# Hand-over from the FFN up-projection to the down-projection: PSUM bank allocation, order of the first down-projection matmuls, and convolution stages of the last up group

A Trainium2 kernel in Tile, reviewed for correctness before it was run.

## The reference

~~~python
import jax, jax.numpy as jnp
from jax import lax
import numpy as np
D_MODEL = 2048
BATCH = 1
SEQ = 256
DEPTH = 1
D_MIX = D_MODEL
CONV_W = D_MIX // 2
CONV_GROUPS = 16
GLA_HEADS = 4
GLA_DV = D_MIX - CONV_W
HEAD_V = GLA_DV // GLA_HEADS
GLA_DK = GLA_DV // 2
HEAD_K = GLA_DK // GLA_HEADS
GATE_RANK = 16
GATE_TAU = 16
CHUNK = 64
CONV_K = 3
D_FF = 5632
EPS = 1e-6
D_IN = 3 * CONV_W + 2 * GLA_DK + 2 * GLA_DV + GATE_RANK
kernel_name = "hybrid_conv_gla_convffn_adaln"
def rmsnorm(x, w):
    x32 = x.astype(jnp.float32)
    y = x32 * lax.rsqrt(jnp.mean(x32 * x32, axis=-1, keepdims=True) + EPS)
    return (y * w.astype(jnp.float32)).astype(x.dtype)
def causal_dwconv3(u, w):
    s = u.shape[1]
    up = jnp.pad(u, ((0, 0), (CONV_K - 1, 0), (0, 0)))
    return up[:, :s] * w[0] + up[:, 1:s + 1] * w[1] + up[:, 2:] * w[2]
def gla_chunked(q, k, v, log_a):
    bsz, s, h, dk = q.shape
    dv = v.shape[-1]
    nc = s // CHUNK
    def to_chunks(t):
        return t.reshape(bsz, nc, CHUNK, h, t.shape[-1]).transpose(1, 0, 3, 2, 4).astype(jnp.float32)
    mask = jnp.tril(jnp.ones((CHUNK, CHUNK), dtype=bool))[None, None, :, :, None]
    def step(state, inp):
        qc, kc, vc, gc = inp
        b = jnp.cumsum(gc, axis=2)
        diff = b[:, :, :, None, :] - b[:, :, None, :, :]
        decay = jnp.exp(jnp.where(mask, diff, -jnp.inf))
        scores = jnp.einsum('bhid,bhjd,bhijd->bhij', qc, kc, decay)
        o = jnp.einsum('bhij,bhje->bhie', scores, vc) + jnp.einsum('bhid,bhde->bhie', qc * jnp.exp(b), state)
        b_last = b[:, :, -1:, :]
        state = jnp.exp(b_last[:, :, 0, :])[..., None] * state + jnp.einsum(
            'bhjd,bhje->bhde', kc * jnp.exp(b_last - b), vc)
        return state, o
    state0 = jnp.zeros((bsz, h, dk, dv), jnp.float32)
    _, o = lax.scan(step, state0, (to_chunks(q), to_chunks(k), to_chunks(v), to_chunks(log_a)))
    return o.transpose(1, 0, 3, 2, 4).reshape(bsz, s, h, dv)
def hybrid_mixer(h, w_in, conv_w, gate_w2, gate_b, gla_norm_w, w_out):
    bsz, s, _ = h.shape
    proj = h @ w_in
    splits = np.cumsum([CONV_W, CONV_W, CONV_W, GLA_DK, GLA_DK, GLA_DV, GLA_DV])
    cb, cc, cx, q, k, v, r, a_lr = jnp.split(proj, splits, axis=-1)
    y_conv = cb * causal_dwconv3(cc * cx, conv_w)
    log_a = jax.nn.log_sigmoid((a_lr @ gate_w2 + gate_b).astype(jnp.float32)) / GATE_TAU
    q = q.reshape(bsz, s, GLA_HEADS, HEAD_K) * (HEAD_K ** -0.5)
    k = k.reshape(bsz, s, GLA_HEADS, HEAD_K)
    v = v.reshape(bsz, s, GLA_HEADS, HEAD_V)
    log_a = log_a.reshape(bsz, s, GLA_HEADS, HEAD_K)
    o = gla_chunked(q, k, v, log_a).astype(h.dtype)
    o = rmsnorm(o, gla_norm_w) * jax.nn.silu(r.reshape(bsz, s, GLA_HEADS, HEAD_V))
    y_gla = o.reshape(bsz, s, GLA_DV)
    return jnp.concatenate([y_conv, y_gla], axis=-1) @ w_out
def conv_ffn(h, w_up, ffn_conv_w, w_down):
    u = causal_dwconv3(h @ w_up, ffn_conv_w)
    g, val = jnp.split(u, 2, axis=-1)
    return (jax.nn.silu(g) * val) @ w_down
def setup_inputs(seed: int = 0) -> dict:
    key = jax.random.key(seed)
    ks = jax.random.split(key, 20)
    n = jax.random.normal
    f = jnp.float32
    L = DEPTH
    return {
        "x": n(ks[0], (BATCH, SEQ, D_MODEL), f),
        "c": n(ks[1], (BATCH, D_MODEL), f),
        "w_mod": n(ks[2], (L, D_MODEL, 6 * D_MODEL), f) * (0.5 * D_MODEL ** -0.5),
        "b_mod": 0.01 * n(ks[3], (L, 6 * D_MODEL), f),
        "mix_pre_w": 1.0 + 0.05 * n(ks[4], (L, D_MODEL), f),
        "mix_post_w": 1.0 + 0.05 * n(ks[5], (L, D_MODEL), f),
        "w_in": n(ks[6], (L, D_MODEL, D_IN), f) * D_MODEL ** -0.5,
        "conv_w": n(ks[7], (L, CONV_K, CONV_W), f) * CONV_K ** -0.5,
        "gate_w2": n(ks[8], (L, GATE_RANK, GLA_DK), f) * GATE_RANK ** -0.5,
        "gate_b": 0.01 * n(ks[9], (L, GLA_DK), f),
        "gla_norm_w": 1.0 + 0.05 * n(ks[10], (L, HEAD_V), f),
        "w_out": n(ks[11], (L, D_MIX, D_MODEL), f) * D_MIX ** -0.5,
        "ffn_pre_w": 1.0 + 0.05 * n(ks[12], (L, D_MODEL), f),
        "ffn_post_w": 1.0 + 0.05 * n(ks[13], (L, D_MODEL), f),
        "w_up": n(ks[14], (L, D_MODEL, 2 * D_FF), f) * D_MODEL ** -0.5,
        "ffn_conv_w": n(ks[15], (L, CONV_K, 2 * D_FF), f) * CONV_K ** -0.5,
        "w_down": n(ks[16], (L, D_FF, D_MODEL), f) * D_FF ** -0.5,
    }
def reference(x, c, w_mod, b_mod, mix_pre_w, mix_post_w, w_in, conv_w, gate_w2, gate_b, gla_norm_w,
              w_out, ffn_pre_w, ffn_post_w, w_up, ffn_conv_w, w_down):
    c_act = jax.nn.silu(c)
    for l in range(DEPTH):
        mod = (c_act @ w_mod[l] + b_mod[l])[:, None, :]
        sh_m, sc_m, g_m, sh_f, sc_f, g_f = jnp.split(mod, 6, axis=-1)
        h = rmsnorm(x, mix_pre_w[l]) * (1 + sc_m) + sh_m
        y = hybrid_mixer(h, w_in[l], conv_w[l], gate_w2[l], gate_b[l], gla_norm_w[l], w_out[l])
        x = x + g_m * rmsnorm(y, mix_post_w[l])
        h = rmsnorm(x, ffn_pre_w[l]) * (1 + sc_f) + sh_f
        y = conv_ffn(h, w_up[l], ffn_conv_w[l], w_down[l])
        x = x + g_f * rmsnorm(y, ffn_post_w[l])
    return x
_drawn_inputs = setup_inputs
def setup_inputs(seed=0):
    import zlib
    import numpy as np
    out = dict(_drawn_inputs(seed))
    spreads = {}
    factors = {'b_mod': 3.431,
     'mix_post_w': 3.486,
     'gate_b': 8.0,
     'gla_norm_w': 7.809,
     'ffn_pre_w': 2.985,
     'ffn_post_w': 3.92}
    for name, (base, spread) in spreads.items():
        noise = np.random.default_rng([zlib.crc32(name.encode()), seed]).standard_normal(out[name].shape)
        drawn = base * np.exp(spread * noise) if base else spread * noise
        out[name] = __import__('jax').numpy.asarray(drawn.astype(out[name].dtype))
    for name, factor in factors.items():
        out[name] = (out[name] * factor).astype(out[name].dtype)
    return out
~~~

## The kernel before

This version deadlocked:

~~~text
DeadlockException: Deadlock detected!
Tile wh_1089_9874 (needed by I-9876, InstTensorCopy from kernel.py::87) is waiting for a slot of tag 'wh' of pool 'wts' (bufs=3); all of that tag's slots are held by wh_1069_9733, wh_1073_9790, wh_1085_9837.
Tile wl_1086_9838 (needed by I-9840, InstTensorTensor from kernel.py::88) is waiting for a slot of tag 'wl' of pool 'wts' (bufs=2); all of that tag's slots are held by wl_1070_9734, wl_1074_9791.
Tile ps_1081_9800 (needed by I-9820, InstMatmult from kernel.py::528) is waiting for a slot of tag 'ps' of pool 'psp' (bufs=8); all of that tag's slots are held by ps_1059_9559, ps_1060_9560, ps_1075_9794, ps_1076_9795, ps_1077_9796, ps_1078_9797, ps_1079_9798, ps_1080_9799.
Tile raw_1099_9968 (needed by I-9969, InstDMACopy from kernel.py::631) is waiting for a slot of tag 'raw' of pool 'wts' (bufs=4); all of that tag's slots are held by raw_1084_9835, raw_1088_9872, raw_1091_9903, raw_1095_9936.
If the tiles on a line above must be live at the same time, raise bufs= for their tag or give some of them another tag.
  line 815, in kernel: build(nc, None, arrays)
  line 805, in build: with _tile.TileContext(nc, **(tc_args or {})) as tc:
~~~

~~~python
from contextlib import ExitStack
import concourse.bass as bass
from concourse import mybir
from concourse._compat import with_exitstack
F32 = mybir.dt.float32
F32R = mybir.dt.float32r
BF16 = mybir.dt.bfloat16
U8 = mybir.dt.uint8
AF = mybir.ActivationFunctionType
ALU = mybir.AluOpType
AX = mybir.AxisListType
P = 128
D = 2048
T = 256
KT = D // P
DFF = 5632
EPS = 1e-6
NMIX = 48
HEADS = 4
TAU = 16.0
QS = 128.0 ** -0.5
CHUNKS = (2, 4, 5, 5)
NMASK = 6
NBIG = 29
NRAW = 4
NHI = 3
NLO = 2
NHF = 2
class Unit:
    def __init__(self, prep, mm, fin=()):
        self.prep, self.mm, self.fin = prep, mm, fin
        self.early, self.pre, self.mid, self.late = [], [], [], []
def spread(steps, units):
    places = [p for u in units for p in (u.early, u.mid)]
    for i, f in enumerate(steps):
        places[i * len(places) // len(steps)].append(f)
def drive(units):
    due = {}
    units[0].prep()
    for i, u in enumerate(units):
        for f in u.early:
            f()
        if i + 1 < len(units):
            units[i + 1].prep()
        for f in u.pre:
            f()
        u.mm()
        for f in u.mid:
            f()
        for f in due.pop(i, ()):
            f()
        for f in u.late:
            f()
        for lag, f in enumerate(u.fin):
            due.setdefault(i + 1 + lag, []).append(f)
    for i in sorted(due):
        for f in due[i]:
            f()
@with_exitstack
def layer_kernel(ctx: ExitStack, tc, x, c, w_mod, b_mod, mix_pre_w, mix_post_w, w_in, conv_w, gate_w2, gate_b,
                 gla_norm_w, w_out, ffn_pre_w, ffn_post_w, w_up, ffn_conv_w, w_down, ident_in, masks_in, out):
    nc = tc.nc
    x, out = x[0], out[0]
    w_mod, w_in, w_out, w_up, w_down = w_mod[0], w_in[0], w_out[0], w_up[0], w_down[0]
    const = ctx.enter_context(tc.tile_pool(name="const", bufs=1))
    small = ctx.enter_context(tc.tile_pool(name="small", bufs=1))
    big = ctx.enter_context(tc.tile_pool(name="big", bufs=NBIG))
    wts = ctx.enter_context(tc.tile_pool(name="wts", bufs=2))
    psp = ctx.enter_context(tc.tile_pool(name="psp", bufs=8, space=bass.MemoryType.PSUM))
    uid = [0]
    def nm(s):
        uid[0] += 1
        return f"{s}_{uid[0]}"
    def slot(shape, dt=F32):
        return big.tile(shape, dt, tag="big", name=nm("big"))
    def bank(shape):
        return psp.tile(shape, F32, tag="ps", name=nm("ps"))
    def col(n, name, dt=F32):
        return const.tile([P, n], dt, tag=name, name=name)
    def raw_tile(shape):
        return wts.tile(shape, F32, tag="raw", name=nm("raw"), bufs=NRAW)
    def stt(o, a, s, b, op0=ALU.mult, op1=ALU.add):
        nc.vector.scalar_tensor_tensor(o, a, s, b, op0=op0, op1=op1)
    def split(raw, shape):
        hi = wts.tile(shape, F32R, tag="wh", name=nm("wh"), bufs=NHI)
        lo = wts.tile(shape, F32R, tag="wl", name=nm("wl"), bufs=NLO)
        nc.scalar.copy(hi, raw)
        nc.vector.tensor_sub(lo, raw, hi.bitcast(F32))
        return hi, lo
    c_sb = col(KT, "c_sb")
    nc.scalar.dma_start(c_sb, c.rearrange("b (p j) -> p (b j)", j=KT))
    c_act = col(KT, "c_act")
    nc.scalar.activation(c_act, c_sb, AF.Silu)
    ident = col(P, "ident")
    nc.scalar.dma_start(ident, ident_in)
    ones = col(P, "ones")
    nc.gpsimd.memset(ones, 1.0)
    eps_t = col(1, "eps_t")
    nc.gpsimd.memset(eps_t, EPS)
    xs = [[slot([P, 1024]) for _ in range(2)] for _ in range(2)]
    NSV = 58
    sv_r = const.tile([NSV, P], F32, tag="sv_r", name="sv_r")
    sv = col(NSV, "sv")
    def small_columns():
        ps = bank([P, NSV])
        nc.tensor.transpose(ps, sv_r, ident[:NSV, :NSV])
        nc.vector.tensor_copy(sv, ps)
    pre_c, fpre_c = sv[:, 0:16], sv[:, 16:32]
    def conv_c(k, o):
        return sv[:, 32 + k * 8 + o:33 + k * 8 + o]
    fcw = const.tile([P, 3, 88], F32, tag="fcw", name="fcw")
    def load_fcw():
        fr = slot([88, 3, P])
        nc.gpsimd.dma_start(fr, ffn_conv_w.rearrange("l k (o p) -> (l o) k p", p=P))
        ps = bank([P, 3, 88])
        for k in range(3):
            nc.tensor.transpose(ps[:, k, :], fr[:, k, :], ident[:88, :88])
        nc.scalar.copy(fcw, ps)
    alr_w = const.tile([P, KT, 16], F32, tag="alr_w", name="alr_w")
    gw = const.tile([17, 512], F32, tag="gw", name="gw")
    def load_small():
        nc.gpsimd.dma_start(sv_r[0:16, :], mix_pre_w.rearrange("l (o p) -> (l o) p", p=P))
        nc.gpsimd.dma_start(sv_r[16:32, :], ffn_pre_w.rearrange("l (o p) -> (l o) p", p=P))
        nc.gpsimd.dma_start(sv_r[32:56, :], conv_w.rearrange("l k (o p) -> (l k o) p", p=P))
        nc.gpsimd.dma_start(sv_r[56:58, :], gla_norm_w.rearrange("l (o p) -> (l o) p", p=P))
        nc.gpsimd.dma_start(alr_w, w_in[:, 6144:6160].rearrange("(k p) n -> p k n", p=P))
    def load_gate():
        nc.gpsimd.dma_start(gw[0:16, :], gate_w2[0])
        nc.gpsimd.dma_start(gw[16:17, :], gate_b)
    def load_x(t):
        for h in range(2):
            nc.sync.dma_start(xs[t][h], x[t * P:(t + 1) * P, h * 1024:(h + 1) * 1024])
    masks = const.tile([P, NMASK, P], U8, tag="masks", name="masks")
    def load_masks():
        masks_f = slot([P, NMASK, P])
        nc.gpsimd.dma_start(masks_f, masks_in)
        nc.vector.tensor_copy(masks, masks_f)
    reset = col(T, "reset")
    nc.gpsimd.memset(reset, 1.0)
    for i in range(4):
        nc.gpsimd.memset(reset[:, i * 64:i * 64 + 1], 0.0)
    w_mod_v = w_mod.rearrange("(p j) (s n) -> p j s n", j=KT, s=6)
    b_mod_v = b_mod.rearrange("l (s n) -> l s n", s=6)
    def mod_pair(s0, a, w, nj):
        m = 2 if w <= 512 else 1
        accs = []
        for s in range(s0, s0 + 2, m):
            acc = slot([P, m, w])
            nc.gpsimd.memset(acc, 0.0)
            nc.gpsimd.dma_start(acc[0:1, :, :], b_mod_v[:, s:s + m, a:a + w])
            accs.append(acc)
        cur = {}
        def step(j):
            if j % nj == 0:
                cur["r"] = raw_tile([P, nj, 2, w])
                if nj == 1:
                    nc.sync.dma_start(cur["r"][:, 0, :, :], w_mod_v[:, j, s0:s0 + 2, a:a + w])
                else:
                    for s in range(2):
                        nc.sync.dma_start(cur["r"][:, :, s, :], w_mod_v[:, j:j + nj, s0 + s, a:a + w])
            for i, acc in enumerate(accs):
                stt(acc, cur["r"][:, j % nj, i * m:(i + 1) * m, :], c_act[:, j:j + 1], acc)
        return [accs[s // m][:, s % m, :] for s in range(2)], [lambda j=j: step(j) for j in range(KT)]
    def mod_wide(s0, n, a):
        w = 2048 // n
        accs, steps = [], []
        cur = {}
        def start():
            for h in range(2):
                acc = slot([P, 1024])
                c0 = h * 1024 if n == 1 else 0
                nc.gpsimd.memset(acc, 0.0)
                nc.gpsimd.dma_start(acc[0:1, :], b_mod_v[:, s0 + (h if n == 2 else 0), a + c0:a + c0 + 1024])
                accs.append(acc)
        def step(j, h):
            if h == 0:
                if j == 0:
                    start()
                cur["r"] = raw_tile([P, n, w])
                nc.sync.dma_start(cur["r"], w_mod_v[:, j, s0:s0 + n, a:a + w])
            r = cur["r"].rearrange("p s n -> p (s n)")
            stt(accs[h], r[:, h * 1024:(h + 1) * 1024], c_act[:, j:j + 1], accs[h])
        return accs, [lambda j=j, h=h: step(j, h) for j in range(KT) for h in range(2)]
    def mod_columns(accs, n, pre, tagname):
        ash = const.tile([P, 2 * n], F32, tag=tagname, name=nm("ash"))
        pss = []
        def products():
            for s in range(2):
                for i in range(n):
                    if i % 4 == 0:
                        pss.append((s, i, min(4, n - i), bank([P, 4, P])))
                    nc.tensor.matmul(pss[-1][3][:, i % 4, :], accs[s][:, i * P:(i + 1) * P], ones,
                                     start=True, stop=True)
        def columns():
            for s, i, m, ps in pss:
                d = ash[:, s * n + i:s * n + i + m]
                if s == 0:
                    nc.vector.tensor_copy(d, ps[:, :m, 0])
                else:
                    stt(d, ps[:, :m, 0], 1.0, pre[:, i:i + m], ALU.add, ALU.mult)
        return ash, products, columns
    def mod_rows(accs, post):
        res = []
        for h in range(2):
            g = slot([P, 1024])
            nc.gpsimd.dma_start(g, post[:, h * 1024:(h + 1) * 1024].rearrange("a n -> (a n)").partition_broadcast(P))
            for q in range(2):
                ps = bank([P, 512])
                s = slice(q * 512, (q + 1) * 512)
                nc.tensor.matmul(ps, ones, accs[h][:, s], start=True, stop=True)
                nc.vector.tensor_mul(g[:, s], ps, g[:, s])
            res.append(g)
        return res
    def rstd_of(ss, n, name):
        s1 = small.tile([P, 1], F32, tag=name + "s", name=nm(name))
        nc.vector.tensor_reduce(s1, ss[:, :n], AX.X, ALU.add)
        r = small.tile([P, 1], F32, tag=name + "r", name=nm(name))
        nc.scalar.activation(r, s1, AF.Sqrt, bias=eps_t, scale=1.0 / D)
        nc.vector.reciprocal(r, r)
        return r
    def warm_sqrt():
        w = small.tile([P, 1], F32, tag="warm", name=nm("warm"))
        nc.scalar.activation(w, eps_t, AF.Sqrt)
    def square_sum(src, dst):
        jk = wts.tile([P, 1024], BF16, tag="junk", name=nm("junk"), bufs=1)
        nc.scalar.activation(jk[:, :src.shape[-1]], src, AF.Square, accum_out=dst)
    def norm_diag(t, name):
        ss = small.tile([P, 2], F32, tag=name + "ss", name=nm(name))
        for h in range(2):
            square_sum(xs[t][h], ss[:, h:h + 1])
        r = rstd_of(ss, 2, name)
        dg = small.tile([P, P], F32, tag=name + "d", name=nm(name))
        nc.vector.tensor_scalar_mul(dg, ident, r)
        return dg
    def modulate(diags, kts, ash, n, base, hts, hf=None, each=None):
        ps = bank([P, 2, T])
        keep = hf is not None
        if not keep:
            hf = wts.tile([P, 2, T], F32, tag="hf", name=nm("hf"), bufs=NHF)
        m = len(kts)
        for i, k in enumerate(kts):
            for t in range(2):
                nc.tensor.matmul(ps[:, i, t * P:(t + 1) * P],
                                 xs[t][k // 8][:, (k % 8) * P:(k % 8 + 1) * P], diags[t], start=True, stop=True)
        for i, k in enumerate(kts):
            b = k - base
            nc.scalar.activation(hf[:, i, :], ps[:, i, :], AF.Identity,
                                 bias=ash[:, b:b + 1], scale=ash[:, n + b:n + b + 1])
            if each:
                each(k, hf[:, i, :])
        if keep:
            return
        j, i0 = kts[0] // 2, kts[0] % 2
        if j not in hts:
            hts[j] = slot([P, 2, 2, T], F32R)
        act_split(hts[j][:, i0:i0 + m, :, :], hf[:, :m, :])
    def act_split(dst, src):
        nc.scalar.copy(dst[:, :, 0, :], src)
        nc.vector.tensor_sub(dst[:, :, 1, :], src, dst[:, :, 0, :].bitcast(F32))
    def pairs(a, b):
        res = []
        while a < b:
            e = min(b, a - a % 2 + 2)
            res.append(tuple(range(a, e)))
            a = e
        return res
    bounds = [0]
    for n in CHUNKS:
        bounds.append(bounds[-1] + n)
    names = ("cb0", "cb1", "cc0", "cc1", "cx0", "cx1", "q", "k", "v0", "v1", "r0", "r1")
    proj = {}
    alr = const.tile([17, T], F32, tag="alr", name="alr")
    nc.gpsimd.memset(alr, 1.0)
    hts = {}
    hf0 = slot([P, CHUNKS[0], T])
    def evac(ci, pair, ps):
        name = names[pair // 2]
        if name not in proj:
            proj[name] = slot([P, 4, T])
        dst = proj[name][:, (pair % 2) * 2:(pair % 2) * 2 + 2, :]
        if ci == 0:
            nc.scalar.activation(dst, ps, AF.Copy, scale=QS if name == "q" else 1.0)
        elif name == "q":
            stt(dst, ps, QS, dst)
        else:
            nc.vector.tensor_add(dst, dst, ps)
    def modulate_chunk(ci, ash):
        k0, k1 = bounds[ci], bounds[ci + 1]
        ps = bank([P, T])
        def gate_part(k, hf):
            nc.tensor.matmul(ps[:16, :], alr_w[:, k, :], hf, start=(k == k0), stop=(k == k1 - 1))
        for kts in pairs(k0, k1):
            modulate(dg1, kts, ash, CHUNKS[ci], k0, hts, hf=hf0 if ci == 0 else None, each=gate_part)
        if ci == 0:
            nc.vector.tensor_copy(alr[:16, :], ps[:16, :])
        else:
            nc.vector.tensor_add(alr[:16, :], alr[:16, :], ps[:16, :])
    def in_units(ci):
        k0, n = bounds[ci], CHUNKS[ci]
        if n <= 4:
            groups = [tuple(range(g, g + 4)) for g in list(range(24, 48, 4)) + list(range(0, 24, 4))]
        else:
            groups = [tuple(range(g, g + 3)) for g in (24, 27, 30, 33)] + [(36, 37), (38, 39)]
            for o, m in ((0, 3), (3, 3), (6, 2)):
                groups += [tuple(range(g + o, g + o + m)) for g in (8, 16, 0)]
            groups += [(40, 41, 42), (43, 44, 45), (46, 47)]
        banks = {}
        def unit(tiles):
            m = len(tiles)
            cur = {}
            def prep():
                r = raw_tile([P, n, m * P])
                nc.sync.dma_start(r, w_in[k0 * P:(k0 + n) * P, tiles[0] * P:(tiles[-1] + 1) * P]
                                  .rearrange("(k p) n -> p k n", p=P))
                cur["w"] = (r,) if ci == 0 else split(r, [P, n, m * P])
            def mm():
                w = cur["w"]
                for o, nt in enumerate(tiles):
                    if nt // 2 not in banks:
                        banks[nt // 2] = bank([P, 2, T])
                    ps = banks[nt // 2][:, nt % 2, :]
                    cs = slice(o * P, (o + 1) * P)
                    for kk in range(n):
                        k = k0 + kk
                        st, sp = kk == 0, kk == n - 1
                        if ci == 0:
                            nc.tensor.matmul(ps, w[0][:, kk, cs], hf0[:, kk, :], start=st, stop=sp)
                        else:
                            ht = hts[k // 2]
                            nc.tensor.matmul(ps, w[0][:, kk, cs], ht[:, k % 2, 0, :], start=st, stop=False)
                            nc.tensor.matmul(ps, w[0][:, kk, cs], ht[:, k % 2, 1, :], start=False, stop=False)
                            nc.tensor.matmul(ps, w[1][:, kk, cs], ht[:, k % 2, 0, :], start=False, stop=sp)
            def fin():
                for nt in tiles:
                    if nt % 2 == 1:
                        evac(ci, nt // 2, banks[nt // 2])
            return Unit(prep, mm, [fin])
        return [unit(g) for g in groups]
    mts = {}
    def conv_pair(i):
        s = slice((i % 2) * 2, (i % 2) * 2 + 2)
        def first():
            cb, cc, cx = (proj[n + str(i // 2)][:, s, :] for n in ("cb", "cc", "cx"))
            nc.vector.tensor_mul(cc, cc, cx)
            for j in range(2):
                nc.vector.tensor_scalar_mul(cx[:, j, :], cc[:, j, :], conv_c(2, 2 * i + j))
            for tap, d in ((1, 1), (0, 2)):
                for j in range(2):
                    stt(cx[:, j, d:], cc[:, j, :T - d], conv_c(tap, 2 * i + j), cx[:, j, d:])
            nc.vector.tensor_mul(cb, cb, cx)
            mts[i] = slot([P, 2, 2, T], F32R)
            nc.scalar.copy(mts[i][:, :, 0, :], cb)
        def second():
            cb = proj["cb" + str(i // 2)][:, s, :]
            nc.vector.tensor_sub(mts[i][:, :, 1, :], cb, mts[i][:, :, 0, :].bitcast(F32))
        return first, second
    gla = {}
    flat = lambda a: a.rearrange("p h t -> p (h t)")
    halves = lambda a, w: flat(a).rearrange("p (n a w) -> p n a w", a=2, w=w)
    def gla_gate0():
        b = gla["b"] = slot([P, HEADS, T])
        gla["qk"] = [(slot([P, HEADS, T]), slot([P, HEADS, T])) for _ in range(2)]
        qb, kb = gla["qk"][0]
        pss = []
        for hh in range(2):
            ps = bank([P, 2, T])
            for i in range(2):
                h = hh * 2 + i
                nc.tensor.matmul(ps[:, i, :], gw[:, h * P:(h + 1) * P], alr, start=True, stop=True)
            pss.append(ps)
        gla["z"] = pss
    def gla_gate1():
        qb, kb = gla["qk"][0]
        for hh, ps in enumerate(gla["z"]):
            nc.scalar.activation(qb[:, hh * 2:hh * 2 + 2, :], ps, AF.Abs)
        nc.scalar.activation(kb, qb, AF.Exp, scale=-1.0)
        nc.scalar.activation(qb, kb, AF.Ln, bias=ones[:, 0:1])
    def gla_gate2():
        b, (qb, kb) = gla["b"], gla["qk"][0]
        for hh, ps in enumerate(gla["z"]):
            hs = slice(hh * 2, hh * 2 + 2)
            stt(kb[:, hs, :], ps, 0.0, qb[:, hs, :], ALU.min, ALU.subtract)
        for h in range(HEADS):
            nc.vector.tensor_tensor_scan(b[:, h, :], reset, kb[:, h, :], 0.0, ALU.mult, ALU.add)
        q2, k2 = gla["qk"][1]
        nc.gpsimd.memset(q2, 0.0)
        nc.gpsimd.memset(k2, 0.0)
    def gla_v(t):
        v = gla.setdefault("v", {})
        v[t] = slot([P, 1024])
        for g in range(2):
            ps = bank([P, 4, P])
            for i in range(4):
                nc.tensor.transpose(ps[:, i, :], proj[f"v{g}"][:, i, t * P:(t + 1) * P], ident)
            nc.scalar.copy(v[t][:, g * 512:(g + 1) * 512], ps)
    def gla_s():
        sa = slot([P, 2, HEADS, P])
        gla["s"] = [sa[:, 0, :, :], slot([P, HEADS, P]), sa[:, 1, :, :]]
        nc.gpsimd.memset(sa, 0.0)
    def gla_scores(kb, qb, jt, it):
        ps = bank([P, HEADS, P])
        for h in range(HEADS):
            nc.tensor.matmul(ps[:, h, :], kb[:, h, jt * P:(jt + 1) * P], qb[:, h, it * P:(it + 1) * P],
                             start=True, stop=True)
        return ps
    def mask_of(i):
        return masks[:, i:i + 1, :].to_broadcast([P, HEADS, P])
    def gla_level(lv):
        w = 1 << max(lv, 0)
        pss = []
        def tensors():
            return (gla["b"], *gla["qk"][lv % 2], proj["q"], proj["k"])
        def diff():
            b, qb, kb, q, k = tensors()
            if lv < 6:
                v3 = lambda a: flat(a).rearrange("p (n m) -> p n m", m=2 * w)
                r = halves(b, w)[:, :, 0, w - 1:w].to_broadcast([P, 512 // w, 2 * w])
                nc.vector.tensor_sub(v3(qb), v3(b), r)
            elif lv == 6:
                bl, kl = halves(b, w), halves(kb, w)
                r = bl[:, :, 0, w - 1:w].to_broadcast([P, 8, w])
                nc.vector.tensor_sub(kl[:, :, 0, :], bl[:, :, 0, :], r)
            else:
                r0, r1, r2 = (b[:, :, i:i + 1].to_broadcast([P, HEADS, 64]) for i in (63, 127, 191))
                nc.vector.tensor_sub(kb[:, :, 64:128], b[:, :, 64:128], r1)
                nc.vector.tensor_sub(kb[:, :, 0:64], b[:, :, 0:64], r0)
                nc.vector.tensor_sub(kb[:, :, 0:64], kb[:, :, 0:64], r1)
                nc.vector.tensor_add(qb[:, :, 192:256], b[:, :, 192:256], r2)
        def decay():
            b, qb, kb, q, k = tensors()
            if lv < 6:
                nc.scalar.activation(halves(kb, w)[:, :, 0, :], halves(qb, w)[:, :, 0, :], AF.Exp, scale=-1.0 / TAU)
                nc.scalar.activation(halves(qb, w)[:, :, 1, :], halves(qb, w)[:, :, 1, :], AF.Exp, scale=1.0 / TAU)
            elif lv == 6:
                kl = halves(kb, w)[:, :, 0, :]
                nc.scalar.activation(kl, kl, AF.Exp, scale=-1.0 / TAU)
                nc.scalar.activation(halves(qb, w)[:, :, 1, :], halves(b, w)[:, :, 1, :], AF.Exp, scale=1.0 / TAU)
            else:
                nc.scalar.activation(kb[:, :, 0:128], kb[:, :, 0:128], AF.Exp, scale=-1.0 / TAU)
                nc.scalar.activation(qb[:, :, 128:192], b[:, :, 128:192], AF.Exp, scale=1.0 / TAU)
                nc.scalar.activation(qb[:, :, 192:256], qb[:, :, 192:256], AF.Exp, scale=1.0 / TAU)
        def mult():
            b, qb, kb, q, k = tensors()
            for o, a, i in ((kb, k, 0), (qb, q, 1)):
                d = halves(o, w)[:, :, i, :]
                nc.vector.tensor_mul(d, d, halves(a, w)[:, :, i, :])
        def products():
            b, qb, kb, q, k = tensors()
            if lv == -1:
                pss.extend(gla_scores(k, q, t, t) for t in range(2))
            elif lv == 7:
                pss.append(gla_scores(kb, qb, 0, 1))
            else:
                pss.extend(gla_scores(kb, qb, t, t) for t in range(2))
        def put():
            s = gla["s"]
            if lv == 7:
                nc.scalar.copy(s[1], pss[0])
                return
            for t, ps in enumerate(pss):
                if lv >= 5:
                    for j0 in range(0, P, 2 * w):
                        nc.scalar.copy(s[2 * t][j0:j0 + w, :, j0 + w:j0 + 2 * w], ps[j0:j0 + w, :, j0 + w:j0 + 2 * w])
                else:
                    nc.vector.copy_predicated(s[2 * t], mask_of(lv + 1), ps)
        return diff, decay, mult, products, put
    def gla_out():
        st = {}
        def outputs():
            v, s = gla["v"], gla["s"]
            st["ss"] = small.tile([P, 2 * HEADS], F32, tag="gss", name="gss")
            st["ps"] = []
            for t in range(2):
                for g in range(2):
                    ps = bank([P, 2, 256])
                    for i in range(2):
                        h = g * 2 + i
                        hs = slice(h * 256, (h + 1) * 256)
                        if t == 0:
                            nc.tensor.matmul(ps[:, i, :], s[0][:, h, :], v[0][:, hs], start=True, stop=True)
                        else:
                            nc.tensor.matmul(ps[:, i, :], s[1][:, h, :], v[0][:, hs], start=True, stop=False)
                            nc.tensor.matmul(ps[:, i, :], s[2][:, h, :], v[1][:, hs], start=False, stop=True)
                    st["ps"].append(ps)
        def norms():
            ss = st["ss"]
            for t in range(2):
                for h in range(HEADS):
                    square_sum(st["ps"][2 * t + h // 2][:, h % 2, :], ss[:, t * 4 + h:t * 4 + h + 1])
            rs = small.tile([P, 2 * HEADS], F32, tag="grs", name="grs")
            nc.scalar.activation(rs, ss, AF.Sqrt, bias=eps_t, scale=1.0 / 256)
            nc.vector.reciprocal(rs, rs)
            st["rs"] = rs
        def scaled():
            rs = st["rs"]
            st["o"] = []
            for t in range(2):
                o = slot([P, 4, 256])
                for h in range(HEADS):
                    nc.scalar.activation(o[:, h, :], st["ps"][2 * t + h // 2][:, h % 2, :], AF.Copy,
                                         scale=rs[:, t * 4 + h:t * 4 + h + 1])
                st["o"].append(o)
        def turn(e2):
            st[e2] = ps = bank([P, 2, T])
            for i in range(2):
                for t in range(2):
                    nc.tensor.transpose(ps[:, i, t * P:(t + 1) * P], st["o"][t][:, e2, i * P:(i + 1) * P], ident)
        def gate(e2):
            r = proj[f"r{e2 // 2}"][:, (e2 % 2) * 2:(e2 % 2) * 2 + 2, :]
            for i in range(2):
                stt(r[:, i, :], st[e2][:, i, :], sv[:, 56 + i:57 + i], r[:, i, :], ALU.mult, ALU.mult)
            mts[4 + e2] = slot([P, 2, 2, T], F32R)
            act_split(mts[4 + e2], r)
        return outputs, norms, scaled, turn, gate
    def gate_silu(g):
        nc.scalar.activation(proj[f"r{g}"], proj[f"r{g}"], AF.Silu)
    ssy = [small.tile([P, 4], F32, tag=f"ssy{t}", name=f"ssy{t}") for t in range(2)]
    zs = [[None, None], [None, None]]
    gpw = []
    def z_part(t, n, ps):
        if zs[t][n // 2] is None:
            zs[t][n // 2] = slot([P, 1024])
        cs = slice((n % 2) * 512, (n % 2 + 1) * 512)
        square_sum(ps, ssy[t][:, n:n + 1])
        nc.vector.tensor_mul(zs[t][n // 2][:, cs], ps, gpw[n // 2][:, cs])
    def dense(ps, a, i, t, w, kk, ns, st, sp):
        ts_ = slice(t * P, (t + 1) * P)
        nc.tensor.matmul(ps, a[:, i, 0, ts_], w[0][:, kk, ns], start=st, stop=False)
        nc.tensor.matmul(ps, a[:, i, 0, ts_], w[1][:, kk, ns], start=False, stop=False)
        nc.tensor.matmul(ps, a[:, i, 1, ts_], w[0][:, kk, ns], start=False, stop=sp)
    def out_units(nh):
        pss = {}
        def unit(k2):
            cur = {}
            def prep():
                r = raw_tile([P, 2, 1024])
                nc.sync.dma_start(r, w_out[k2 * 256:(k2 + 1) * 256, nh * 1024:(nh + 1) * 1024]
                                  .rearrange("(k p) n -> p k n", p=P))
                cur["w"] = split(r, [P, 2, 1024])
            def mm():
                if not pss:
                    pss.update({(t, n): bank([P, 512]) for t in range(2) for n in range(2)})
                order = [(kk, t) for t in range(2) for kk in range(2)] if k2 == 7 else \
                    [(kk, t) for kk in range(2) for t in range(2)]
                for kk, t in order:
                    for n in range(2):
                        dense(pss[t, n], mts[k2], kk, t, cur["w"], kk, slice(n * 512, (n + 1) * 512),
                              k2 == 0 and kk == 0, k2 == 7 and kk == 1)
            def fin():
                for t in range(2):
                    for n in range(2):
                        z_part(t, nh * 2 + n, pss[t, n])
            return Unit(prep, mm, [fin] if k2 == 7 else [])
        return [unit(k2) for k2 in range(8)]
    h2 = {}
    gs = [None] * 11
    part = {}
    def ffn_stages(og, mode, pss):
        gi, val = og % 11, og >= 11
        ch = og * 4 if not val else 44 + gi * 4
        st = {}
        def taps(o0):
            for tap, d in ((1, 1), (0, 2)):
                for o in range(o0, o0 + 2):
                    stt(st["c"][:, o, d:], st["u"][o][:, :T - d], fcw[:, tap, ch + o:ch + o + 1], st["c"][:, o, d:])
        def first():
            if mode == "part":
                part[og] = slot([P, 4, T])
                for o in range(4):
                    nc.scalar.copy(part[og][:, o, :], pss[o])
                return
            st["u"] = pss
            if mode == "rest":
                st["u"] = [part[og][:, o, :] for o in range(4)]
                for u, ps in zip(st["u"], pss):
                    nc.vector.tensor_add(u, u, ps)
            st["c"] = slot([P, 4, T])
            if not val:
                gs[gi] = st["c"]
            for o in range(4):
                nc.scalar.activation(st["c"][:, o, :], st["u"][o], AF.Copy, scale=fcw[:, 2, ch + o:ch + o + 1])
            if mode == "all":
                taps(0)
        def second():
            if mode == "rest":
                taps(0)
            taps(2)
        def third():
            if val:
                nc.vector.tensor_mul(gs[gi], gs[gi], st["c"])
            else:
                nc.scalar.activation(st["c"], st["c"], AF.Silu)
        return [first] if mode == "part" else [first, second, third]
    def up_units(og, ks, mode):
        c0 = og * 512 if og < 11 else DFF + (og - 11) * 512
        pss = []
        def unit(k0):
            cur = {}
            def prep():
                r = raw_tile([P, 4, 512])
                nc.sync.dma_start(r, w_up[k0 * P:(k0 + 4) * P, c0:c0 + 512].rearrange("(k p) n -> p k n", p=P))
                cur["w"] = split(r, [P, 4, 512])
            def mm():
                wh, wl = cur["w"]
                if k0 == ks[0]:
                    pss.extend(bank([P, T]) for _ in range(4))
                for kk in range(4):
                    k = k0 + kk
                    ht = h2[k // 2]
                    st, sp = (k == ks[0]), (k == ks[-1])
                    for o in range(4):
                        cs = slice(o * P, (o + 1) * P)
                        nc.tensor.matmul(pss[o], wh[:, kk, cs], ht[:, k % 2, 0, :], start=st, stop=False)
                        nc.tensor.matmul(pss[o], wh[:, kk, cs], ht[:, k % 2, 1, :], start=False, stop=False)
                        nc.tensor.matmul(pss[o], wl[:, kk, cs], ht[:, k % 2, 0, :], start=False, stop=sp)
            return Unit(prep, mm, ffn_stages(og, mode, pss) if k0 + 4 > ks[-1] else [])
        return [unit(k0) for k0 in range(ks[0], ks[-1], 4)]
    NK = DFF // P
    LASTK = 4
    down = {}
    gts = {}
    def finish_row(t):
        r = rstd_of(ssy[t], 4, f"rz{t}")
        for h in range(2):
            stt(xs[t][h], zs[t][h], r, xs[t][h])
            nc.sync.dma_start(out[t * P:(t + 1) * P, h * 1024:(h + 1) * 1024], xs[t][h])
    def down_unit(k):
        cur = {}
        def prep():
            r = raw_tile([P, 2048])
            nc.sync.dma_start(r, w_down[k * P:(k + 1) * P, :])
            if k < NK - LASTK:
                w = split(r, [P, 2048])
                cur["w"] = [(a.rearrange("p (k n) -> p k n", k=1), 0) for a in w]
            else:
                his, los = [], []
                for h in range(2):
                    hi, lo = slot([P, 1, 1024], F32R), slot([P, 1, 1024], F32R)
                    src = r[:, h * 1024:(h + 1) * 1024].rearrange("p (k n) -> p k n", k=1)
                    nc.scalar.copy(hi, src)
                    nc.vector.tensor_sub(lo, src, hi.bitcast(F32))
                    his.append(hi)
                    los.append(lo)
                down[k] = (his, los)
            if k % 2 == 0:
                gts[k // 2] = slot([P, 2, 2, T], F32R)
                act_split(gts[k // 2], gs[k // 4][:, k % 4:k % 4 + 2, :])
        def mm():
            if k == 0:
                down["ps"] = {(t, n): bank([P, 512]) for t in range(2) for n in range(4)}
            if k < NK - LASTK:
                for t in range(2):
                    for n in range(4):
                        dense(down["ps"][t, n], gts[k // 2], k % 2, t, [a for a, _ in cur["w"]], 0,
                              slice(n * 512, (n + 1) * 512), k == 0, False)
            elif k == NK - 1:
                for t in range(2):
                    for n in range(4):
                        for kl in range(NK - LASTK, NK):
                            his, los = down[kl]
                            dense(down["ps"][t, n], gts[kl // 2], kl % 2, t, (his[n // 2], los[n // 2]), 0,
                                  slice((n % 2) * 512, (n % 2 + 1) * 512), False, kl == NK - 1)
        def fin():
            for t in range(2):
                zs[t][0] = zs[t][1] = None
            for t in range(2):
                for n in range(4):
                    z_part(t, n, down["ps"][t, n])
                finish_row(t)
        return Unit(prep, mm, [fin] if k == NK - 1 else [])
    accs, steps = mod_pair(0, bounds[0] * P, CHUNKS[0] * P, 4)
    load_small()
    for j, f in enumerate(steps):
        f()
        if j in (3, 7):
            load_x(j // 4)
    small_columns()
    dg1 = [norm_diag(t, f"n1{t}") for t in range(2)]
    ash, products, columns = mod_columns(accs, CHUNKS[0], pre_c[:, :CHUNKS[0]], "ash0")
    products()
    columns()
    modulate_chunk(0, ash)
    chunks = [in_units(ci) for ci in range(len(CHUNKS))]
    outs = [out_units(nh) for nh in range(2)]
    owait = outs[0] + outs[1]
    for ci in range(1, len(CHUNKS)):
        n, us = CHUNKS[ci], chunks[ci - 1]
        st = {}
        def begin(ci=ci, n=n, st=st):
            accs, steps = mod_pair(0, bounds[ci] * P, n * P, 2 if n <= 4 else 1)
            st["accs"], st["steps"] = accs, steps
        def gemv(j, st=st):
            st["steps"][j]()
        us[0].early.append(begin)
        spread([lambda j=j, g=gemv: g(j) for j in range(KT)], us[:-2])
        def cols(ci=ci, n=n, st=st):
            st["ash"], products, st["columns"] = mod_columns(st["accs"], n, pre_c[:, bounds[ci]:bounds[ci + 1]], f"ash{ci}")
            products()
        us[-2].early.append(cols)
        us[-2].late.append(lambda st=st: st["columns"]())
        us[-2].late.append(lambda ci=ci, st=st: modulate_chunk(ci, st["ash"]))
    tail = chunks[-1] + owait
    gacc, gsteps = mod_wide(2, 1, 0)
    spread(gsteps, chunks[-1])
    owait[4].late.append(lambda: gpw.extend(mod_rows(gacc, mix_post_w)))
    f1, fsteps = mod_wide(3, 2, 0)
    spread(fsteps, owait[2:15])
    st_f = {}
    def f_columns(i, accs):
        st_f[i], products, columns = mod_columns(accs, 8, fpre_c[:, i * 8:i * 8 + 8], f"ashf{i}")
        products()
        columns()
    chunks[1][0].late.append(load_gate)
    chunks[1][0].late.append(load_masks)
    tail[0].late.append(gla_gate0)
    tail[1].early.append(gla_gate1)
    tail[1].late.append(gla_gate2)
    levels = [-1, 0, 1, 2, 3, 4, 5, 6, 7]
    tail[3].late.append(gla_s)
    tail[7].late.append(lambda: gla_v(0))
    tail[8].late.append(lambda: gla_v(1))
    G0 = 3
    for i, lv in enumerate(levels):
        diff, decay, mult, products, put = gla_level(lv)
        if lv >= 0:
            tail[G0 + i].late.append(diff)
            tail[G0 + i + 1].early.append(decay)
            tail[G0 + i + 1].late.append(mult)
        tail[G0 + i + 2].early.append(products)
        tail[G0 + i + 2].late.append(put)
    outputs, norms, scaled, turn, gate = gla_out()
    GO = G0 + len(levels) + 3
    tail[GO].early.append(outputs)
    tail[GO].late.append(norms)
    tail[GO + 1].early.append(scaled)
    tail[17].late.append(lambda: gate_silu(0))
    tail[18].late.append(lambda: gate_silu(1))
    for e in range(4):
        tail[18 + e // 2].late.append(lambda e=e: gate(e))
    for e in range(4):
        tail[17 + e // 2].late.append(lambda e=e: turn(e))
    for i, u in enumerate((9, 12, 13, 15)):
        c1, c2 = conv_pair(i)
        tail[u].late.append(c1)
        tail[u + 1].late.append(c2)
    owait[8].late.append(warm_sqrt)
    owait[9].late.append(load_fcw)
    A = [0, 11, 1, 12, 2, 13, 3, 14, 4, 15]
    s1 = [u for og in A for u in up_units(og, range(8), "part")]
    rest = [[u for og in (g, g + 11) for u in up_units(og, range(8, 16), "rest")] for g in range(5)]
    full = [[u for og in (g, g + 11) for u in up_units(og, range(16), "all")] for g in range(5, 11)]
    s2 = []
    for i in range(6):
        s2 += (rest[i] if i < 5 else []) + full[i]
    def second_norm():
        owait[-1].fin[0]()
        owait[-1].fin = []
        f_columns(0, f1)
        ry = [rstd_of(ssy[t], 4, f"ry{t}") for t in range(2)]
        dg2 = []
        for t in range(2):
            for h in range(2):
                stt(xs[t][h], zs[t][h], ry[t], xs[t][h])
            dg2.append(norm_diag(t, f"n2{t}"))
        st_f["dg"] = dg2
        for k in range(0, 8, 2):
            modulate(dg2, (k, k + 1), st_f[0], 8, 0, h2)
    s1[0].pre.append(second_norm)
    f2, fsteps2 = mod_wide(3, 2, 1024)
    spread(fsteps2, s1[:-2])
    def rest_norm():
        f_columns(1, f2)
        for k in range(8, 16, 2):
            modulate(st_f["dg"], (k, k + 1), st_f[1], 8, 8, h2)
    s1[-1].pre.append(rest_norm)
    gacc2, gsteps2 = mod_wide(5, 1, 0)
    spread(gsteps2, s2[4:60])
    def rows2():
        gpw[:] = mod_rows(gacc2, ffn_post_w)
    s2[61].late.append(rows2)
    downs = [down_unit(k) for k in range(NK)]
    downs[4].late.append(warm_sqrt)
    drive([u for c in chunks for u in c] + owait + s1 + s2 + downs)
_INS = ['x', 'c', 'w_mod', 'b_mod', 'mix_pre_w', 'mix_post_w', 'w_in', 'conv_w', 'gate_w2', 'gate_b', 'gla_norm_w',
        'w_out', 'ffn_pre_w', 'ffn_post_w', 'w_up', 'ffn_conv_w', 'w_down']
_OUTS = [((1, 256, 2048), 'float32')]
def _constants():
    import numpy as np
    j = np.arange(P)[:, None]
    i = np.arange(P)[None, :]
    masks = np.zeros((P, NMASK, P), np.float32)
    masks[:, 0] = i == j
    for lv in range(NMASK - 1):
        w = 1 << lv
        m = (i // (2 * w) == j // (2 * w)) & (i // w % 2 == 1) & (j // w % 2 == 0)
        masks[:, lv + 1] = m
    return {"ident": np.eye(P, dtype=np.float32), "masks": masks}
def build(nc, tc_args=None, arrays=None):
    import concourse.tile as _tile
    args = []
    for name, a in arrays.items():
        args.append(nc.dram_tensor(f"in_{name}_dram", a.shape, mybir.dt.from_np(a.dtype), kind="ExternalInput").ap())
    for i, (shape, dtype) in enumerate(_OUTS):
        args.append(nc.dram_tensor(f"out_{i}_dram", shape, getattr(mybir.dt, dtype), kind="ExternalOutput").ap())
    with _tile.TileContext(nc, **(tc_args or {})) as tc:
        with tc.manual_schedule():
            layer_kernel(tc, *args)
def kernel(**inputs):
    import numpy as np
    import concourse.bacc as bacc
    from concourse.bass_utils import run_bass_kernel_spmd
    arrays = {name: np.ascontiguousarray(inputs[name]) for name in _INS}
    arrays.update(_constants())
    nc = bacc.Bacc("TRN2", target_bir_lowering=False, num_devices=1)
    build(nc, None, arrays)
    r = run_bass_kernel_spmd(nc, [{f"in_{n}_dram": a for n, a in arrays.items()}], core_ids=[0])
    return r.results[0]["out_0_dram"]
~~~

## The change

The down-projection needs all eight PSUM banks, while the last up-projection group still holds four when it begins. The change starts token tile 0 alone in the first down unit, on the four free banks. It opens the banks of token tile 1 in the second unit, which catches up on the first weight slab from its kept split tiles. The last up group also runs both convolution stages directly after the first down unit, so its banks come free one unit earlier.

~~~diff
--- before.py
+++ after.py
@@ -589,9 +589,12 @@
             if val:
                 nc.vector.tensor_mul(gs[gi], gs[gi], st["c"])
             else:
                 nc.scalar.activation(st["c"], st["c"], AF.Silu)
-        return [first] if mode == "part" else [first, second, third]
+        def both():
+            first()
+            second()
+        return [first] if mode == "part" else [both, third] if og == 21 else [first, second, third]
     def up_units(og, ks, mode):
         c0 = og * 512 if og < 11 else DFF + (og - 11) * 512
         pss = []
         def unit(k0):
@@ -616,9 +619,9 @@
             return Unit(prep, mm, ffn_stages(og, mode, pss) if k0 + 4 > ks[-1] else [])
         return [unit(k0) for k0 in range(ks[0], ks[-1], 4)]
     NK = DFF // P
     LASTK = 4
-    down = {}
+    down = {"ps": {}}
     gts = {}
     def finish_row(t):
         r = rstd_of(ssy[t], 4, f"rz{t}")
         for h in range(2):
@@ -630,9 +633,9 @@
             r = raw_tile([P, 2048])
             nc.sync.dma_start(r, w_down[k * P:(k + 1) * P, :])
             if k < NK - LASTK:
                 w = split(r, [P, 2048])
-                cur["w"] = [(a.rearrange("p (k n) -> p k n", k=1), 0) for a in w]
+                cur["w"] = [a.rearrange("p (k n) -> p k n", k=1) for a in w]
             else:
                 his, los = [], []
                 for h in range(2):
                     hi, lo = slot([P, 1, 1024], F32R), slot([P, 1, 1024], F32R)
@@ -645,15 +648,17 @@
             if k % 2 == 0:
                 gts[k // 2] = slot([P, 2, 2, T], F32R)
                 act_split(gts[k // 2], gs[k // 4][:, k % 4:k % 4 + 2, :])
         def mm():
-            if k == 0:
-                down["ps"] = {(t, n): bank([P, 512]) for t in range(2) for n in range(4)}
             if k < NK - LASTK:
-                for t in range(2):
+                down[k] = cur["w"]
+                todo = {0: [(0, 0)], 1: [(1, 0), (0, 1), (1, 1)]}.get(k, [(k, 0), (k, 1)])
+                for kk, t in todo:
                     for n in range(4):
-                        dense(down["ps"][t, n], gts[k // 2], k % 2, t, [a for a, _ in cur["w"]], 0,
-                              slice(n * 512, (n + 1) * 512), k == 0, False)
+                        if kk == 0:
+                            down["ps"][t, n] = bank([P, 512])
+                        dense(down["ps"][t, n], gts[kk // 2], kk % 2, t, down[kk], 0,
+                              slice(n * 512, (n + 1) * 512), kk == 0, False)
             elif k == NK - 1:
                 for t in range(2):
                     for n in range(4):
                         for kl in range(NK - LASTK, NK):
~~~

## The check

The check is the build for the chip, then a run in the instruction-level simulator with its race detector on. The run must end, and the outputs must be finite and agree with the reference within bounds. The ways it can end:

A. it passes
B. a data race: two accesses to the same memory (SBUF, PSUM or DRAM) that nothing orders, a PSUM bank conflict among them
C. a semaphore race: a wait that different increments can meet, or an increment or clear that is not ordered with a wait and can change what the wait sees
D. deadlock or hang: instructions wait on each other for ever, whether the build finds the cycle, the simulator stops, or the run times out
E. NaN or inf turns up in an output or on the way
F. wrong values: finite, but they differ from the reference by more than the check allows
G. a read of memory that was never written or still holds another tile's data, or an access out of bounds
H. the build refuses the kernel: no space, an operand or instruction that the hardware rules do not allow, or a check of the builder such as low-precision accumulation
I. the chip stops the program with an error

## The review, before the run

Call the last up unit L (group og 21, k0=12). Down units 0, 1, 2 are then L+1, L+2, L+3. `drive` emits, per unit: prep of the next unit, `mm`, due stages, late work. The earlier deadlock report shows that each engine keeps its own order while engines run ahead of one another. Two og 21 banks had been freed by `first`, although `first` is emitted after the blocked `mm`.

**PSUM banks.** og 10 ends at L-4, and its `first` at L-3 and `second` at L-2 free its four banks. og 21 holds the other four.
- `mm` of down 0 runs `[(0, 0)]` and opens four banks, 4+4=8.
- `both` falls due in L+1. Its ACT copies and eight DVE taps are the last readers of og 21's banks.
- `mm` of down 1 runs `(1,0)` on open banks, then `(0,1)` opens four more in the banks just freed.
- Nothing that `both` needs comes later than PE's `mm` of L, so this wait closes.

**Split weights; this deserves the least trust.** `wl` has NLO=2. Slab 0 is now read until `mm` of down 1, yet `prep` of down 2 is emitted before it, so three `wl` tiles overlap in program order.
- DVE order: `lo` of 1, the taps of `both`, `lo` of 2 (waits for slab 0), gts[1], `third`.
- PE order: (0,0), (1,0), (0,1), (1,1). The (0,1) matmuls need slab 0, gts[0] and og 21's banks. All come from DVE and ACT work ahead of `lo` of 2.
- DVE therefore stalls, PE reaches (0,1), slab 0 is released and DVE resumes. There is no cycle. Had `second` stayed in L+2, it would have sat behind `lo` of 2 and closed the loop.
- `wh` has three slots: slab 2 takes L's slot, and slab 3 waits for `mm` of down 1. From down 2 on, two `wl` tiles suffice again.
- `raw` (4) only limits prefetch on the sync queue.

**Slots of `big` (29).** Around L the live tiles are xs 4, gs 11, gpw 2, h2 8 and gts[0], 26 in all. The h2 tiles go after L. At the tail there are xs 4, gpw 2, sixteen hi/lo tiles of the last four slabs and gts[20..21], 24 in all. With the new zs 4 that is 28, even if nothing is freed. First writers in the down phase alternate ACT and DVE in code order without inversion.

**Accumulation.** Each bank gets `start` only from `kk == 0`, as the first of its twelve-byte-independent `dense` triples. Both token tiles then see slabs 0, 1, 2…39 and 40…43. Stop comes at `kl == NK - 1`. The Trainium skill's PSUM page says a starting matmul clears the written bits of the whole bank; each (t, n) owns a full 512-column bank, so no other group is touched.

**Shapes and keys.** `down[kk]` is now a list of `[P,1,2048]` views, and `dense` indexes `w[0][:, 0, ns]`. The last four slabs store `(his, los)` under the same integer keys. The key `"ps"` does not collide. No reader of the former pair form remains.

**Stages.** og 21 is always mode "all", so `first` does taps 0–1 and `second` taps 2–3. `third` at L+2 multiplies gs[10], whose SiLU ran at L-1. The first reader of gs[10] is prep of down 40.

**Other suspicion.** `owait[-1].fin` is already queued when `second_norm` calls it and clears it, so it runs twice. The second run rewrites zs and ssy with equal values after their use. Its four banks plus four for s1[0] make eight. It wastes time but stays correct.

**Checked safe.** The GLA levels read only finite stale halves, which are masked away. Projection evacuation precedes conv, gate and v uses. VectorE instructions have at most one PSUM tensor input. zs is reset before the final `z_part`. Cross-engine ordering comes from Tile's tracking. The three-term hi/lo products are unchanged.

What remains is that the tail after down 0 had not been reached before.

Chances: A 0.81, B 0.02, C 0.01, D 0.06, E 0.01, F 0.04, G 0.02, H 0.02, I 0.01.

Forecast: A

## The result

The version passed the check.

## Why

The passing run decides the main question: the build finds an order for all engines, and values, race detector and bounds hold. The earlier deadlock report shows which wait the change had to open.

**Where the earlier version stopped.** Let L be the last up unit. Counting `nm` calls from og 21's banks in L-3 makes those banks 1057 to 1060. The split pairs of down 0, 1 and 2 are then 1069/1070, 1073/1074 and 1085/1086, and the down banks start at 1075. The same count reaches `raw_1099` for down 6 if `warm_sqrt` takes one name, so it fits the report throughout.

Code order in that version:
1. og 21's banks are opened (L-3).
2. `wl_1070` is written (prep of down 0, in L).
3. `wl_1074` is written (prep of down 1, in L+1).
4. `mm` of down 0 asks for eight banks (L+1).
5. `first` follows (L+1).
6. Prep of down 2 writes `wl_1086` (L+2).
7. `second` follows (L+2).

The waiters and holders follow from that order. PE had six down banks and waited for the seventh, `ps_1081`. `ps_1059` and `ps_1060`, whose last readers are `taps(2)` in `second`, were still held. On DVE, `second` stood behind the `tensor_sub` into `wl_1086`. That needed a slot held by `wl_1070` or `wl_1074`, whose last readers were down matmuls behind PE's wait.

**What opens it.** `return [first] if mode == "part" else [both, third] if og == 21 else [first, second, third]` puts all taps of og 21 in L+1, ahead of `lo` of down 2. The four banks then depend only on work already in front of that DVE stall.

**Slab 0 lives longer.** `{0: [(0, 0)], 1: [(1, 0), (0, 1), (1, 1)]}` reads slab 0 until down 1, while `lo` of down 2 waits for its slot. PE needs the hi and lo tiles of slabs 0 and 1, gts[0] and og 21's banks to get there. All precede the stalled instruction, so the wait ends. Keeping the separate `second` with this new order would free only two banks for `(0, 1)` and deadlock again (by trace, not run).

**Accumulation.** `if kk == 0:` opens the bank, and the start flag is also `kk == 0`. Passing `k == 0` as the flag would leave token tile 1's banks without a start, adding to old data wherever an earlier matmul left the written bits set. Indexing `gts[kk // 2], kk % 2` and `down[kk]` matters equally: for token tile 1, using `k` in the gts index alone would pair slab 0 with slab 1's activations, and using it in both would count slab 1 twice and drop slab 0. Either gives finite wrong values (not run).

**Last group.** `third` moves to L+2, still after og 10's SiLU at L-1 and long before prep of down 40 reads gs[10].

**Not settled.** No run has only one half of the change. By trace, `both` alone would already clear the old eight-bank request, because it precedes `lo` of down 2. The matmul order then lets PE also run slab 1 for token tile 0 before it needs og 21's banks; the old order could already start on the four free banks. That share is not run, and neither is any timing.

## On a chip

No chip run is shown. The Trainium skill's page "ScalarE: Activation LUTs" gives measured exp errors of up to 165 ULP and a loose sqrt budget, and nothing shown says whether the simulator follows those tables, so the error margin on a chip is open. Whether the DVE stall at down 2 costs time there is also open.

## The review in hindsight

The forecast was right, and the step that decided it was writing out the DVE queue and the PE queue around down 1. "Had `second` stayed in L+2, it would have sat behind `lo` of 2 and closed the loop" names the earlier cycle and shows why the new stage order escapes it. Marking the split weights as the least trusted place, with three `wl` tiles against NLO=2, was the right choice.

There are gaps in the side work. The count of `big` slots around L does not mention og 21's `st["c"]`. That tile is first written in L+1, from banks that L fills, so 26 holds up to then. Adding it and gts[1] while still counting all eight h2 tiles gives 28, which fits 29. The phrase "twelve-byte-independent `dense` triples" means nothing. The true statement is three matmuls per `dense` call, with the start flag on the first one for `kk == 0`.

The review traced the new matmul order without the stage move, but not the stage move without the new order. Tracing the old `mm` against the new `both` shows that the stage move alone opens the old wait.

## What to carry to other kernels

When a deadlock report names a bank and a weight slot together in a kernel under `tc.manual_schedule()`, list each engine's instructions in code order and find the release that stands behind the stalled write. Moving that release ahead of the stall can open that wait without more buffers; then trace the new order again for other cycles.

When a matmul is deferred to a later trip, recheck how long its operands hold their slots, check that the bank opening and the start flag sit on the first matmul issued into each bank, and check that the operand index follows the deferred slab, not the current trip.
